# A change to a kernel

A Trainium2 kernel in raw Bass. Each change is traced through the code before it is run; then its result is given, and at the end why.

## The inputs

From the reference program:

~~~python
D_MODEL = 2048
BATCH = 1
SEQ = 256
DEPTH = 1
N_META = 16
BLOCK = 128
PAD = BLOCK - N_META
MIX_W = D_MODEL
GROUP_W = MIX_W // 4
SSM_W = GROUP_W
SSM_H = 16
SSM_G = SSM_W // SSM_H
SSM_P = 64
ML_HEADS = 4
ML_DH = GROUP_W // ML_HEADS
ML_CONV = 4
FX_HEADS = 4
FX_DH = GROUP_W // FX_HEADS
POOL_WINDOWS = (2, 4, 8, 16)
POOL_GW = GROUP_W // len(POOL_WINDOWS)
D_FF = 4 * D_MODEL
EPS = 1e-6
NEG = -1e30
IN_SPLIT = (SSM_W, GROUP_W, GROUP_W, GROUP_W, GROUP_W, ML_HEADS, ML_HEADS, GROUP_W, GROUP_W, GROUP_W, FX_HEADS, GROUP_W)
IN_COLS = sum(IN_SPLIT)
F32 = jnp.float32
_first_inputs = first_inputs
_narrow_inputs = first_inputs
DEPTH_2 = 2
MLA_HEADS = 8
MLA_NOPE_DIM = 128
MLA_ROPE_DIM = 64
MLA_V_DIM = 128
Q_LORA_RANK = 512
KV_LORA_RANK = 256
MLA_WIDTH = MLA_HEADS * MLA_V_DIM
RET_HEADS = 8
RET_QK_DIM = 128
RET_V_DIM = 128
RET_WIDTH = RET_HEADS * RET_V_DIM
RET_CHUNK = 128
MIX_WIDTH = MLA_WIDTH + RET_WIDTH
D_FF_2 = 4 * D_MODEL
Q_BLOCK = 128
def setup_inputs(seed=0):
    out = dict(first_inputs(seed))
    for name, value in second_inputs(seed + 1).items():
        if name != "x":
            out[name + "_2"] = value
    return out
def setup_inputs(seed=0):
    import zlib
    import numpy as np
    out = dict(_drawn_inputs(seed))
    spreads = {}
    factors = {'attn_norm_2': 8.0,
     'q_norm_2': 8.0,
     'kv_norm_2': 8.0,
     'w_uq_2': 4.157,
     'beta_attn_2': 64.0,
     'beta_ret_2': 8.0,
     'mlp_norm_2': 8.0,
     'final_norm_2': 7.726}
    for name, (base, spread) in spreads.items():
        noise = np.random.default_rng([zlib.crc32(name.encode()), seed]).standard_normal(out[name].shape)
        drawn = base * np.exp(spread * noise) if base else spread * noise
        out[name] = __import__('jax').numpy.asarray(drawn.astype(out[name].dtype))
    for name, factor in factors.items():
        out[name] = (out[name] * factor).astype(out[name].dtype)
    return out
~~~

## The kernel

This version passes the check below. Parts that the changes do not touch are left out, as marked.

~~~python
import math
from contextlib import ExitStack
import numpy as np
import concourse.bass as bass
from concourse import mybir
F32 = mybir.dt.float32
F32R = mybir.dt.float32r
I32 = mybir.dt.int32
ALU = mybir.AluOpType
ACT = mybir.ActivationFunctionType
AX = mybir.AxisListType
P = 128
# ... lines 13 to 17 left out
META = 16
L = META + SEQ
# ... lines 20 to 29 left out
TAPS = 4
SSM_G, SSM_H, SSM_P = 32, 16, 64
ST = SSM_G * SSM_P // P
# ... lines 33 to 35 left out
T_U, T_MQ, T_MK, T_MV, T_MO, T_FQ, T_FK, T_FV, T_PU = range(0, 36, 4)
# ... lines 37 to 45 left out
V_PRE_MIX, V_PRE_FFN, V_LAM_RE, V_LAM_IM, V_LOG_DT, V_D, V_GLU_B, V_CONV, V_ML_G, V_POOL = (
# ... lines 47 to 49 left out
V_ALL = V_LAYER + DEPTH2 * V_PER_LAYER
# ... lines 51 to 79 left out
STAGES = dict(
    first_norm=dict(ss=1, rsr=1, xn=2, tr=KD, trhi=KD, xt=KD), w_in1=dict(quad=10, tile=18, evA=36),
    w_out=dict(quad=5, half=1), post=dict(sq=RT, ssum=RT, ss=RT, mo0=CHUNKS, resid0=CHUNKS, resid=CHUNKS),
    pre_ffn=NORM, up=dict(quad=16, tile=48, uph=64, upd=64), down=dict(quad=16, sth=64, stl=64, half=1),
    col=dict(col=1), pre_attn=NORM, w_in2a=dict(quad=4, evA=4, evD=4, half=1),
    w_in2b=dict(quad=4, evA=4, evD=4, half=1), w_in2c=dict(quad=2, evA=2, evD=2, half=1),
    lora_norm=dict(ss=1, rsr=1, tr=3, trhi=3, xt=3), w_uq=dict(quad=1, evA=3, evD=3, half=1),
    w_ukv=dict(quad=1, evA=4, evD=4), rope=dict(rope=2),
# ... lines 88 to 91 left out
PROJECTED = {0: (COL_U, T_U), 2: (COL_FQ, T_FQ), 3: (COL_FQ + 512, T_FK), 4: (COL_FQ + 1024, T_FV),
             5: (COL_MQ, T_MQ), 6: (COL_MQ + 512, T_MK), 7: (COL_PU, T_PU), 8: (COL_MQ + 1024, T_MV),
             9: (COL_MQ + 1536, T_MO)}
LAST = 9
def tiles_before(q):
    return 0 if q == 0 else 4 * (q - 1)
# ... lines 98 to 131 left out
def build(nc, A, out, place, n_const):
    with ExitStack() as ctx:
# ... lines 134 to 139 left out
        xT1 = sb("xT", [P, KD, 2, L], F32R)
        xT = xT1[:, :, :, :].rearrange("p k s t -> p (k s t)")[:, 0:KD * 2 * SEQ].rearrange(
            "p (k n) -> p k n", k=KD)
        under = nc.alloc_sbuf_tensor_at("under_xT", [P, KD * 2 * L], F32, offset=xT_at)
# ... lines 144 to 147 left out
        big = sb("big", [P, 16384])
        small = sb("small", [P, 2048])
        cst = sb("cst", [P, n_const])
        cols = sb("cols", [P, V_ALL])
# ... lines 152 to 172 left out
        pT = carve(big, 0, 36, L)
        WORK = 36 * L
        bur, bui, st1, st2, st3, st4 = [carve(big, WORK + 2 * L * i, 2, L) for i in range(2, 8)]
        prm = carve(big, WORK + 16 * L, 15, ST)
        yT = carve(big, WORK + 16 * L + 24 * ST, UT, SEQ)
        load_b = carve(big, WORK, 2, ST, SSM_H)
        bbar = carve(big, WORK + 512, 2, ST, SSM_H)
        zb = carve(big, WORK + 1024, 2, ST, 32)
        load_c = carve(big, WORK + 2048, 2, UT, P)
        Bt = carve(small, 0, 2, UT, P)
        Ct = carve(small, 1024, 2, ST, 32)
# ... lines 184 to 190 left out
        graw = carve(big, WORK + 16 * L + 24 * ST + UT * SEQ, 3, L)
        qkc = pT[:, T_MQ:T_MQ + 8, :]
        tok = slice(META, L)
        flat_x = x[:, :, :].rearrange("p r n -> p (r n)")
        rot = [[carve(flat_x, 2 * L * (2 * i + c), 2, L) for c in range(2)] for i in range(2)]
        rt1 = carve(flat_x, 9 * L, 2, L)
        v1M = carve(flat_x, 11 * L, HEADS1, DH + 1)
        vfM = carve(flat_x, 11 * L + 516, HEADS1, DH)
        gcol = carve(flat_x, 11 * L + 1028, 24)
        em = carve(flat_x, 11 * L + 1052, RT, HEADS1)
        hst = carve(flat_x, 11 * L + 1060, 8)
        gbias = carve(flat_x, 11 * L + 1068, 3)
        ones = carve(flat_x, 11 * L + 1071, 1)
        FINE, COARSE = 16, L // 16
        fine_c, fine_s = [carve(under_stage, ST * FINE * i, ST, FINE) for i in range(2)]
        coarse_c, coarse_s = [carve(under_stage, 2 * ST * FINE + ST * COARSE * i, ST, COARSE) for i in range(2)]
        dbl = [carve(under_stage, 2 * ST * (FINE + COARSE) + ST * FINE // 2 * i, ST, FINE // 2) for i in range(4)]
        soft_f = carve(under_stage, 2 * ST * (FINE + COARSE), 2, L)
# ... lines 209 to 211 left out
        colrow = [carve(big, 8192, P), carve(big, WORK + 16 * L + 15 * ST, P)]
        dt_rows = big[V_LOG_DT:V_LOG_DT + ST, 8448:8450]
# ... lines 214 to 229 left out
        top_row = carve(rope_cs, 0, L)
# ... lines 231 to 236 left out
        names = ["raw0", "raw1", "raw2", "raw3", "rawg0", "rawg1", "rawg2", "rawg3",
                 "ar", "bct", "bt", "bu", "bur", "col", "cols", "cpy", "ct", "cv1", "cv2", "dS", "em", "evA",
# ... lines 239 to 245 left out
        sig = {n: ctx.enter_context(nc.semaphore(n)) for n in names}
# ... lines 247 to 250 left out
        def _(sp):
# ... lines 252 to 272 left out
            with nc.allow_non_contiguous_dma(reason="vectors"):
# ... lines 274 to 284 left out
                vector(V_CONV, A["ml_conv_w"].rearrange("o t (k n) -> (o t k) n", n=P))
# ... lines 286 to 302 left out
            for u in range(4):
                sp.wait_ge(sig["lo"], 4 * (Q + 1) + u - 3)
                tile = raw[:, u, 0:4 * P].rearrange("p (k n) -> p k n", k=4)
                for (c0, at, width), loaded in zip(GATES, ("raw", "rawg", "rawh")):
# ... lines 307 to 369 left out
        def _(pe):
# ... lines 371 to 474 left out
            pe.wait_ge(sig["cols"], 1)
# ... lines 476 to 481 left out
            def project(q, after={}, first=False):
                for u in range(4):
                    pair, half = divmod(u, 2)
                    need_panel(Q + q, u)
                    for j in range(2):
                        if half == 0:
                            if q == 2 and pair == j == 0:
                                pe.wait_ge(sig["evG"], len(GATES))
                            before = tiles_before(q) + 2 * pair + j - 1
                            if before > 0:
                                pe.wait_ge(sig["evA"], before)
                        for kk in range(8):
# ... lines 494 to 496 left out
                            last = three(psum(j, L), whi[:, u % 2, c:c + P], wlo[:, u % 2, c:c + P], k,
# ... lines 498 to 508 left out
            def gates():
                for u in range(4):
                    need_panel(Q + GATE_STAGE, u)
                    if u == 0:
                        pe.wait_ge(sig["evA"], 3)
                    for kk in range(4):
                        k, c = 4 * u + kk, kk * P
                        last = three(psum(0, L), whi[:, u % 2, c:c + P], wlo[:, u % 2, c:c + P], k, k == 0, k == KD - 1)
# ... lines 517 to 530 left out
            def b_u(s):
                a, half = divmod(s, 2)
                if half == 0:
                    pe.wait_ge(sig["evA"], a + 1)
                pe.wait_ge(sig["yev"], s + 2)
                for jj in range(2):
                    q = slice(64 * half + 32 * jj, 64 * half + 32 * jj + 32)
                    for c in range(2):
                        last = mm(psum(2 + 2 * jj + c, L), Bt[q, c, a, :], pT[q, T_U + a, :], start=True, stop=True)
# ... lines 540 to 548 left out
            def values_in(t, bank):
                for r in range(RT):
                    tr(psum(bank, P, at=r * P), pT[:, t, META + r * P:META + (r + 1) * P], ident)
                tr(psum(bank, P, META, at=SEQ), pT[:, t, 0:META], ident).then_inc(sig["vtr"], 1)
# ... lines 553 to 561 left out
            def fox_scores(h):
                if h == 0:
                    pe.wait_ge(sig["evA"], tiles_before(4))
                    pe.wait_ge(sig["cols"], 2)
# ... lines 566 to 569 left out
                for r in range(RT):
                    keys = META + (r + 1) * P
                    c0 = r * (META + P)
                    mm(psum(6, keys, at=c0), pT[:, T_FQ + h, META + r * P:META + (r + 1) * P],
                       pT[:, T_FK + h, 0:keys], start=True, stop=False)
                    last = mm(psum(6, keys, at=c0), select[:, h, :], graw[0:HEADS1, 2, 0:keys], start=False, stop=True)
                last.then_inc(sig["fsc"], 1)
            def fox_values_in(h):
# ... lines 578 to 581 left out
                if h < 2:
                    pe.wait_ge(sig["evA"], tiles_before(4) + 2)
                else:
                    pe.wait_ge(sig["evA"], tiles_before(5))
# ... lines 586 to 593 left out
            def fox_values(h):
                pe.wait_ge(sig["ft"], h + 1)
                v = [pT[:, T_FV + h, r * P:r * P + P] for r in range(RT)]
# ... lines 597 to 599 left out
            def ml_values_in(h):
                if h == 0:
                    pe.wait_ge(sig["fmix"], HEADS1)
                    pe.wait_ge(sig["evA"], tiles_before(LAST))
# ... lines 604 to 629 left out
            def pool_mix():
                pe.wait_ge(sig["ld_pw"], 16)
                pe.wait_ge(sig["pl"], 1)
                for g in range(4):
                    last = mm(psum(4 + g // 2, SEQ, at=SEQ * (g % 2)), pool_w[:, g, :], pT[:, T_PU + g, tok], start=True, stop=True)
                last.then_inc(sig["pw"], 1)
            def ml_scores(h):
# ... lines 637 to 642 left out
                mm(psum(6, P, at=SEQ), qkc[:, 4 + h, META + P:L], qkc[:, h, META + P:L], start=True, stop=True)
                mm(psum(7, SEQ, META), qkc[:, 4 + h, 0:META], qkc[:, h, tok], start=True, stop=True)
                mm(psum(7, SEQ, at=SEQ), select[:, h, :], top_row[0:HEADS1, tok], start=True, stop=True).then_inc(sig["msc"], 1)
            def ml_out(h):
                pe.wait_ge(sig["sm"], h + 1)
                n = DH + 1
                v = pT[:, T_MV + h, 0:2 * n].rearrange("p (r n) -> p r n", r=RT)
# ... lines 650 to 678 left out
            def mix_free(half, r):
                if (half, r) == (0, 0):
                    pe.wait_ge(sig["evA"], STAGES["w_in1"]["evA"])
                if (half, r) == (0, 1):
                    pe.wait_ge(sig["yev"], ST // 2 + 2)
# ... lines 684 to 727 left out
            with pe.Fori(0, DEPTH2) as layer:
# ... lines 729 to 731 left out
                def copied(ev):
                    return lambda r, n: pe.wait_ge(sig["evD" if r else "evA"], ev["evD" if r else "evA"] + n + 1)
# ... lines 734 to 739 left out
                def latents():
                    pe.wait_ge(sig["evA"], b["evA"] + 4)
# ... lines 742 to 786 left out
                def head_transposes(i):
                    if i == 0:
                        pe.wait_ge(sig["rope"], rope["rope"] + 1)
                        pe.wait_ge(sig["evA"], evk["evA"] + 2)
# ... lines 791 to 810 left out
                def head_scores(i):
                    pe.wait_ge(sig["evT"], at["evT"] + i + 1)
                    if i == 0:
                        pe.wait_ge(sig["evA"], evk["evA"] + 4)
# ... lines 815 to 878 left out
        def _(act):
# ... lines 880 to 922 left out
            def up(then, extra={}):
                at = st.stage("up")
                Q, t0, u0 = at["quad"], at["tile"], at["upd"]
                def tiles(g, bank, first=False):
# ... lines 927 to 935 left out
                quad(Q + 1, D, {1: lambda: tiles(0, 0, first=True), **extra})
                with act.Fori(1, 8) as i:
                    quad(Q + 2 * i, D, {1: lambda: tiles(2 * i - 1, 4)})
                    quad(Q + 2 * i + 1, D, {1: lambda: tiles(2 * i, 0)})
                return lambda: tiles(15, 4)
# ... lines 941 to 985 left out
            def rows_hi(k0, k1):
                act.wait_ge(sig["cols"], 1)
                for k in range(k0, k1):
                    act.wait_ge(sig["tr"], first["tr"] + k + 1)
                    fn(xT1[:, k, 0, :], psum(4 + k % 4, L), ACT.Copy, scale=cols[:, V_PRE_MIX + k:V_PRE_MIX + k + 1])\
# ... lines 991 to 994 left out
            def tiles(q, pair):
                n = tiles_before(q) // 2 + pair
                for j in range(2):
# ... lines 998 to 1001 left out
                    act.copy(pT[:, PROJECTED[q][1] + 2 * pair + j, :], psum(j, L)).then_inc(sig["evA"], 1)
            def gate_tiles():
                act.wait_ge(sig["pan"], 4 * (Q + GATE_STAGE) + 4)
                for j, (c0, q, width) in enumerate(GATES):
                    act.copy(graw[0:HEADS1, j, :], ps[q:q + HEADS1, 0, 0:L]).then_inc(sig["evG"], 1)
# ... lines 1007 to 1016 left out
            def late_columns():
                act.wait_ge(sig["cpy2"], 1)
                act.copy(cols[:, P:V_ALL], psum(6, V_ALL - P)).then_inc(sig["cols"], 1)
# ... lines 1020 to 1022 left out
            def values_out(t, h, bank, width, into, intoM):
                act.wait_ge(sig["vtr"], h + 1)
                act.copy(pT[:, t, 0:2 * width].rearrange("p (r n) -> p r n", r=RT)[:, :, 0:DH],
# ... lines 1026 to 1041 left out
            def fox_out(h):
                act.wait_ge(sig["fv"], h + 1)
                act.copy(pT[:, T_FQ + h, tok], psum(7, SEQ)).then_inc(sig["fmix"], 1)
            for u in range(4):
                if u == 0:
                    act.wait_ge(sig["cols"], 1)
                    fn(prm[:, 0, :], cols[:, V_LOG_DT:V_LOG_DT + ST], ACT.Exp).then_inc(sig["prm_a"], 1)
# ... lines 1049 to 1058 left out
                if u == 2:
                    tiles(U_STAGE, 0)
            for u in range(4):
# ... lines 1062 to 1064 left out
                if u == 0:
                    tiles(U_STAGE, 1)
            for q in range(2, LAST + 1):
# ... lines 1068 to 1073 left out
                else:
                    tiles(q - 1, 1)
# ... lines 1076 to 1082 left out
                if q == LAST:
                    act.wait_ge(sig["fmix"], HEADS1)
                    act.wait_ge(sig["s5rot"], ST // 2)
                    act.copy(stage[:, :, 0:SEQ], pT[:, T_FQ:T_FQ + 4, tok]).then_inc(sig["fxs"], 1)
# ... lines 1087 to 1093 left out
                tiles(q, 0)
# ... lines 1095 to 1115 left out
            def gate_z(j):
                act.wait_ge(sig["pan"], 4 * Q + (2, 3, 5, 6)[j])
                fn(sig_z[:, j, :], psum(4 + j % 2, SEQ, at=SEQ), ACT.Sigmoid, bias=cols[:, V_GLU_B + 4 + j:V_GLU_B + 5 + j])\
                    .then_inc(sig["zs"], 1)
            def high(k0, t0, done):
                act.copy(xT[:, k0:k0 + 4, 0:SEQ], pT[:, t0:t0 + 4, tok]).then_inc(sig[done], 1)
# ... lines 1122 to 1124 left out
            tiles(LAST, 1)
# ... lines 1126 to 1128 left out
            act.wait_ge(sig["cv1"], 1)
# ... lines 1130 to 1139 left out
            act.wait_ge(sig["evA"], STAGES["w_in1"]["evA"])
            fn(pT[:, T_MO:T_MO + 4, tok], pT[:, T_MO:T_MO + 4, tok], ACT.Sigmoid).then_inc(sig["sg"], 1)
# ... lines 1142 to 1169 left out
            pre, _, then = norm("pre_ffn", cols[:, V_PRE_FFN:V_PRE_FFN + KD], 12288, R_FFN)
            def sums_and_hi():
                post(sums, 4 * at["quad"] + 20, lambda r: 1.0, mix_bank, (2, 3))
                norm_hi(pre, cols[:, V_PRE_FFN:V_PRE_FFN + KD], banks=FIRST_BANKS)
# ... lines 1174 to 1181 left out
            with act.Fori(0, DEPTH2) as layer:
# ... lines 1183 to 1188 left out
                def banks_to(dst, width, scale=1.0):
                    for n, c0 in enumerate(range(0, width, 512)):
                        w = min(512, width - c0)
                        fn(dst[:, c0:c0 + w], psum(n, w), ACT.Copy, scale=scale).then_inc(sig["evA"], 1)
# ... lines 1193 to 1201 left out
                def latent_squares():
                    act.wait_ge(sig["evD"], a["evD"] + 2)
                    act.wait_ge(sig["evA"], a["evA"] + 2)
# ... lines 1205 to 1236 left out
                act.wait_ge(sig["evA"], c["evA"] + 2)
                for r in range(RT):
                    fn(proj[:, r, C_RG:W_IN2], proj[:, r, C_RG:W_IN2], ACT.Silu)
                def q_rows():
# ... lines 1241 to 1243 left out
                    for bank in Q_LEAVE[0]:
                        n = Q_BANKS[0].index(bank)
                        fn(flat[:, n * 512:(n + 1) * 512], psum(bank), ACT.Copy, scale=rs[:, R_Q:R_Q + 1])\
                            .then_inc(sig["evA"], 1)
                k = st.stage("w_ukv")
                quad(k["quad"], 1024, {1: q_rows})
                for half in range(2):
                    act.wait_ge(sig["pan"], 4 * k["quad"] + 2 * half + 2)
                    for n in range(2):
                        fn(kv[:, 0, 4 * half + 2 * n:4 * half + 2 * n + 2, :].rearrange("p h n -> p (h n)"),
                           psum(2 * half + n), ACT.Copy, scale=rs[:, R_KV:R_KV + 1]).then_inc(sig["evA"], 1)
# ... lines 1255 to 1330 left out
        def _(dve):
            st = Steps()
            tt, ts, stt, copy = dve.tensor_tensor, dve.tensor_scalar, dve.scalar_tensor_tensor, dve.tensor_copy
            MUL, ADD, SUB = ALU.mult, ALU.add, ALU.subtract
# ... lines 1335 to 1353 left out
            def norm_lo(at, gains, first=0, banks=range(KD // 2)):
                for b in banks:
                    dve.wait_ge(sig["trhi"], at["trhi"] + b + 1)
                    for j in range(2):
                        k = (first + 2 * b + j) % KD
                        last = stt(xT[:, k, SEQ:2 * SEQ], psum(b, SEQ, at=SEQ * j), gains[:, k:k + 1],
# ... lines 1360 to 1379 left out
            def up(then, extra={}):
                at = st.stage("up")
                Q, h0 = at["quad"], at["uph"]
                def tiles(g, bank):
                    for j in range(4):
                        dve.wait_ge(sig["uph"], h0 + 4 * g + j + 1)
                        tt(up_lo[:, j % 2, :], psum(bank + j, SEQ), up_lo[:, j % 2, :], ADD)
                        dve.drain()
                        stt(hT[:, bass.ds(4 * g + j, 1), :].rearrange("p o n -> p (o n)"), up_lo[:, j % 2, :], 0.0,
                            up_lo[:, j % 2, :], ALU.max, MUL).then_inc(sig["upd"], 1)
                quad(Q, D, then, begun=1)
                quad(Q + 1, D, {1: lambda: tiles(0, 0), **extra})
                with dve.Fori(1, 8) as i:
                    quad(Q + 2 * i, D, {1: lambda: tiles(2 * i - 1, 4)})
                    quad(Q + 2 * i + 1, D, {1: lambda: tiles(2 * i, 0)})
                return lambda: tiles(15, 4)
# ... lines 1396 to 1414 left out
            def add_to_x(name, at, pan, scale=None):
                st.stage(name)
                for r in range(RT):
                    complete(r, at, pan)
                    for n in range(CHUNKS):
                        c = slice(n * 512, (n + 1) * 512)
                        if scale:
                            last = stt(x[:, r, c], psum(4 * r + n), scale(r), x[:, r, c], MUL, ADD)
                        else:
                            last = tt(x[:, r, c], x[:, r, c], psum(4 * r + n), ADD)
                        if r:
                            last.then_inc(sig["resid"], 1)
            def post(gains_loaded, scale=None, bank_of=lambda r, n: 4 * r + n):
                at = st.stage("post")
                def total(r):
                    dve.wait_ge(sig["sq"], at["sq"] + r + 1)
                    dve.tensor_reduce(ss[:, R_POST + r:R_POST + r + 1], ss_parts[:, 4 * r:4 * r + 4], AX.X, ADD)\
# ... lines 1432 to 1443 left out
                def normed(r, n, s):
                    return stt(mo[:, r, chunk(n)], psum(bank_of(r, n)), s, gain[:, chunk(n)], MUL, MUL)
# ... lines 1446 to 1455 left out
                for n in range(CHUNKS):
# ... lines 1457 to 1460 left out
                    tt(x[:, 1, chunk(n)], x[:, 1, chunk(n)], mo[:, 1, chunk(n)], ADD).then_inc(sig["resid"], 1)
            dve.wait_ge(sig["ld_dt"], 16)
            copy(colrow[0][V_LOG_DT:V_LOG_DT + ST, :].rearrange("j (g p) -> j g p", g=2),
                 dt_rows.unsqueeze(2).to_broadcast([ST, 2, SSM_P])).then_inc(sig["dtr"], 1)
# ... lines 1465 to 1469 left out
            for c in (slice(0, D // 2), slice(D // 2, D)):
                for r in range(RT):
                    last = ts(x[:, r, c], x[:, r, c], rs[:, r:r + 1], None, MUL)
                last.then_inc(sig["xn"], 1)
                if c.start == 0:
                    dve.wait_ge(sig["cpy"], 1)
                    copy(cols[:, 0:P], psum(0, P)).then_inc(sig["cols"], 1)
            def rows_lo(k0, k1):
                for k in range(k0, k1):
                    dve.wait_ge(sig["trhi"], first["trhi"] + k + 1)
                    stt(xT1[:, k, 1, :], psum(4 + k % 4, L), cols[:, V_PRE_MIX + k:V_PRE_MIX + k + 1],
                        xT1[:, k, 0, :].bitcast(F32), MUL, SUB).then_inc(sig["xt"], 1)
            lam_re, lam_im = cols[:, V_LAM_RE:V_LAM_RE + ST], cols[:, V_LAM_IM:V_LAM_IM + ST]
            pr = lambda i: prm[:, i, :]
            def angles():
# ... lines 1485 to 1490 left out
                ts(pr(3), pr(4), 0.5, None, MUL).then_inc(sig["prm_b"], 1)
            def c_blocks():
                dve.wait_ge(sig["zeros"], 1)
                dve.wait_ge(sig["ct"], 1)
                for c in range(2):
                    blocks = psum(4 + c).rearrange("p (j g h) -> p j g h", j=ST, g=2)
                    for g in range(2):
                        q = slice(64 * g, 64 * g + 64)
                        last = ts(Ct[q, c, :, 16 * g:16 * g + 16], blocks[q, :, g, :], -1.0 if c else 1.0, None, MUL)
                last.then_inc(sig["yev"], 1)
            def first_power():
# ... lines 1502 to 1504 left out
                ts(pr(6), pr(6), -2.0, 1.0, MUL, ADD).then_inc(sig["prm_c"], 1)
            def powers():
# ... lines 1507 to 1512 left out
                ts(pr(8), pr(8), -1.0, None, ADD)
                tt(pr(10), pr(10), pr(11), ADD)
# ... lines 1515 to 1521 left out
                tt(pr(11), pr(11), pr(12), ADD)
                tt(pr(13), pr(13), pr(14), SUB)
                dve.drain()
                tt(pr(11), pr(11), pr(10), MUL)
                tt(pr(13), pr(13), pr(10), MUL)
                dve.drain()
            def b_blocks():
                dve.wait_ge(sig["ld_ssm"], 16 * N_SSM_LOADS)
                dve.wait_ge(sig["zeros"], 1)
                wide = lambda i: pr(i).unsqueeze(2).to_broadcast([P, ST, SSM_H])
                for c in range(2):
                    tt(bbar[:, 0, :, :], load_b[:, c, :, :], wide(11), MUL)
                    tt(bbar[:, 1, :, :], load_b[:, 1 - c, :, :], wide(13), MUL)
                    dve.drain()
                    for g in range(2):
                        q = slice(64 * g, 64 * g + 64)
                        tt(zb[q, c, :, 16 * g:16 * g + 16], bbar[q, 0, :, :], bbar[q, 1, :, :], ADD if c else SUB)
                    dve.drain()
                dve.engine_nop().then_inc(sig["zb"], 1)
            def b_rows():
                dve.wait_ge(sig["bt"], 1)
                copy(Bt[:, 0, :, :].rearrange("p a n -> p (a n)"), psum(6))
                copy(Bt[:, 1, :, :].rearrange("p a n -> p (a n)"), psum(7)).then_inc(sig["yev"], 1)
            def turn_back(s):
                rot_c, rot_s = rot[s % 2]
                dve.wait_ge(sig["s5rot"], s + 1)
                dve.wait_ge(sig["bu"], s + 1)
                both = ps[:, 2:6, 0:L].rearrange("p (j c) n -> p j c n", c=2)
                re, im = both[:, :, 0, :], both[:, :, 1, :]
                tt(st1, re, rot_c, MUL)
                tt(st2, im, rot_s, MUL)
                tt(st3, im, rot_c, MUL)
                tt(st4, re, rot_s, MUL)
                dve.drain()
                tt(bur, st1, st2, ADD)
                tt(bui, st3, st4, SUB)
            def scan(s):
                dve.drain()
                for jj in range(2):
                    decay_j = prm[:, 7, 2 * s + jj:2 * s + jj + 1].to_broadcast([P, L])
                    dve.tensor_tensor_scan(st1[:, jj, :], decay_j, bur[:, jj, :], 0.0, MUL, ADD)
                    dve.tensor_tensor_scan(st2[:, jj, :], decay_j, bui[:, jj, :], 0.0, MUL, ADD)
            def turn(s):
                rot_c, rot_s = rot[s % 2]
                dve.drain()
                tt(bur[:, :, 0:SEQ], st1[:, :, tok], rot_c[:, :, tok], MUL)
                tt(bui[:, :, 0:SEQ], st2[:, :, tok], rot_s[:, :, tok], MUL)
                tt(st3[:, :, 0:SEQ], st1[:, :, tok], rot_s[:, :, tok], MUL)
                tt(st4[:, :, 0:SEQ], st2[:, :, tok], rot_c[:, :, tok], MUL)
                dve.drain()
                tt(bur[:, :, 0:SEQ], bur[:, :, 0:SEQ], bui[:, :, 0:SEQ], SUB)
                dve.drain()
                tt(bui[:, :, 0:SEQ], st3[:, :, 0:SEQ], st4[:, :, 0:SEQ], ADD).then_inc(sig["yst"], 1)
            def y_rows(s):
                a, half = divmod(s, 2)
# ... lines 1577 to 1582 stand in the diff
                dve.memset(ones[:, 0:1], 1.0)
                for i in range(2):
                    f, b = graw[0:HEADS1, 1 + i, :], gbias[0:HEADS1, 1 + i:2 + i]
                    ts(f, f, b, 0.0, ADD, ALU.min)
                dve.drain()
                tt(graw[0:HEADS1, 1:3, :], graw[0:HEADS1, 1:3, :], soft_f[0:HEADS1, :, :], SUB)
                dve.drain()
                one = ones[0:HEADS1, 0:1].to_broadcast([HEADS1, L])
                dve.tensor_tensor_scan(soft_f[0:HEADS1, 1, :], one, graw[0:HEADS1, 2, :], 0.0, MUL, ADD)
                dve.tensor_tensor_scan(soft_f[0:HEADS1, 0, :], one, graw[0:HEADS1, 1, :], 0.0, MUL, ADD)
                dve.drain()
                ts(graw[0:HEADS1, 2, :], soft_f[0:HEADS1, 1, :], -(DH ** 0.5), None, MUL).then_inc(sig["g3f"], 1)
            def gate_tops():
                one = ones[0:HEADS1, 0:1].to_broadcast([HEADS1, L])
                ts(graw[0:HEADS1, 0, :], graw[0:HEADS1, 0, :], gbias[0:HEADS1, 0:1], None, ADD)
                dve.drain()
                tt(graw[0:HEADS1, 0, :], graw[0:HEADS1, 0, :], soft_f[0:HEADS1, 0, :], SUB)
                dve.drain()
                dve.tensor_tensor_scan(top_row[0:HEADS1, :], one, graw[0:HEADS1, 0, :], 0.0, MUL, ALU.max)
                dve.drain()
                tt(graw[0:HEADS1, 1, :], soft_f[0:HEADS1, 0, :], top_row[0:HEADS1, :], ADD).then_inc(sig["g3"], 1)
            def gate_columns():
                dve.wait_ge(sig["g4"], 1)
                copy(gcol[:, 0:8], psum(7, 8))
                copy(gcol[0:META, 8:12], psum(7, 4, META, at=8))
                copy(gcol[:, 12:20], psum(7, 8, at=12)).then_inc(sig["g5"], 1)
            fox_spans = ((0, META + P), (META + P, 416))
            def fox_tops(h):
                dve.wait_ge(sig["fsc"], h + 1)
                if h:
                    dve.wait_ge(sig["fx"], h)
                tt(fox_p, psum(6, 416), const("mask_fox"), ADD).then_inc(sig["fl"], 1)
                dve.drain()
                for r, (c0, c1) in enumerate(fox_spans):
                    dve.tensor_reduce(hl[:, h, 6 + r:7 + r], fox_p[:, c0:c1], AX.X, ALU.max)
                dve.drain()
                ts(hl[:, h, 0:RT], hl[:, h, 6:6 + RT], -(DH ** -0.5), None, MUL).then_inc(sig["fp"], 1)
            def fox_weights(h):
                dve.wait_ge(sig["fe"], h + 1)
                dve.reciprocal(hl[:, h, 4:4 + RT], hl[:, h, 2:2 + RT])
                dve.drain()
                for r, (c0, c1) in enumerate(fox_spans):
                    last = ts(fox_p[:, c0:c1], fox_p[:, c0:c1], hl[:, h, 4 + r:5 + r], None, MUL)
                last.then_inc(sig["fn"], 1)
            Q = st.stage("w_in1")["quad"]
            rows_lo(0, 4)
            quad(Q, D, {1: lambda: (rows_lo(4, 8), angles()), 2: lambda: (first_power(), rows_lo(8, KD)),
                        3: powers, 4: b_blocks})
            quad(Q + GATE_STAGE, 4 * P, {1: b_rows, 3: c_blocks})
            dve.wait_ge(sig["ld_cst2"], 16)
            for q in range(2, LAST + 1):
                s = q - 2
                split(Q + q, 0, D)
                if q - 5 in range(HEADS1):
                    fox_weights(q - 5)
                turn_back(s)
                split(Q + q, 1, D)
                scan(s)
                split(Q + q, 2, D)
                turn(s)
                split(Q + q, 3, D)
                if q == 2:
                    gate_sums()
                if q == 3:
                    gate_tops()
                if q == 4:
                    gate_columns()
# ... lines 1650 to 1655 stand in the diff
            last.then_inc(sig["yt"], 1)
            Q = st.stage("w_out")["quad"]
            def panel(n):
                width = D if MIX_PANELS[n][0] == "mix" else 1024
                dve.wait_ge(sig["hi"], 4 * Q + n + 1)
                tt(wlo[:, n % 2, 0:width], raw[:, n % 4, 0:width], whi[:, n % 2, 0:width].bitcast(F32), SUB)\
                    .then_inc(sig["lo"], 1)
            def pool_out():
                dve.wait_ge(sig["pw"], 1)
                dve.wait_ge(sig["cols"], 2)
                for g in range(4):
                    last = ts(pT[:, T_PU + g, tok], psum(4 + g // 2, SEQ, at=SEQ * (g % 2)),
                              cols[:, V_POOL + g:V_POOL + g + 1], None, MUL)
                last.then_inc(sig["pm"], 1)
            mask = const("mask_ml")
            def ml_args(h):
                dve.wait_ge(sig["msc"], h + 1)
                if h:
                    dve.wait_ge(sig["nv"], h)
                top = psum(7, SEQ, at=SEQ)
                tt(att[:, 0:SEQ], top, mask[:, 0:SEQ], ADD)
                tt(att[:, SEQ:384], top[:, P:SEQ], mask[:, SEQ:384], ADD)
                copy(attM[0:META, :], top[0:META, :]).then_inc(sig["ar"], 1)
            def ml_weights(h):
                dve.wait_ge(sig["wm"], h + 1)
                stt(att, psum(6, 384), DH ** -0.5, att, MUL, MUL)
                stt(attM[0:META, :], psum(7, SEQ, META), DH ** -0.5, attM[0:META, :], MUL, MUL).then_inc(sig["sm"], 1)
            def ml_rows(h):
                dve.wait_ge(sig["nv"], h + 1)
                o = psum(6, 2 * (DH + 1)).rearrange("p (r n) -> p r n", r=RT)
                m = HEADS1 + h
                dve.tensor_reduce(hl[:, m, 0:RT], o[:, :, DH:DH + 1], AX.X, ALU.max, apply_absolute_value=True)
                dve.drain()
                tt(hl[:, m, 0:RT], hl[:, m, 0:RT], em[:, :, h], ALU.max)
                dve.drain()
                dve.reciprocal(hl[:, m, 2:2 + RT], hl[:, m, 0:RT])
                dve.drain()
                for r in range(RT):
                    last = ts(hnat[:, r, h, :], o[:, r, 0:DH], hl[:, m, 2 + r:3 + r], None, MUL)
                last.then_inc(sig["nh"], 1)
            def glu_out(j):
                dve.wait_ge(sig["zs"], j + 1)
                stt(yT[:, j, :], psum(4 + j % 2, SEQ), cols[:, V_GLU_B + j:V_GLU_B + j + 1], sig_z[:, j, :], ADD, MUL)\
                    .then_inc(sig["mix"], 1)
            def low(k0, source, high, done):
                dve.wait_ge(sig[high], 1)
                tt(xT[:, k0:k0 + 4, SEQ:2 * SEQ], source, xT[:, k0:k0 + 4, 0:SEQ].bitcast(F32), SUB).then_inc(sig[done], 1)
            panel(0)
            pool_out()
            low(4, yT, "gsh", "gst")
            dve.wait_ge(sig["vev"], 2 * HEADS1)
            dve.memset(pT[:, T_MV:T_MV + 4, 0:2 * (DH + 1)].rearrange("p h (r n) -> p h r n", r=RT)[:, :, :, DH:DH + 1], 1.0)
            dve.memset(v1M[0:META, :, DH:DH + 1], 1.0)
# ... lines 1709 to 1715 left out
            low(12, pT[:, T_PU:T_PU + 4, tok], "pxs", "pxl")
# ... lines 1717 to 1742 left out
            dve.tensor_reduce(hst, square, AX.X, ADD).then_inc(sig["mst"], 1)
# ... lines 1744 to 1746 left out
            tt(flat, flat, hst.unsqueeze(2).to_broadcast([P, 8, DH]), MUL).then_inc(sig["hn"], 1)
# ... lines 1748 to 1750 left out
            for h in range(HEADS1):
                last = stt(pT[:, T_MO + h, tok], psum(6 + h // 2, SEQ, at=SEQ * (h % 2)), cols[:, V_ML_G + h:V_ML_G + h + 1],
                           pT[:, T_MO + h, tok], MUL, MUL)
            last.then_inc(sig["mlx"], 1)
            low(4, pT[:, T_MO:T_MO + 4, tok], "mxs", "mxl")
            for n in range(11, 20):
                panel(n)
            def rope_angles():
# ... lines 1759 to 1761 left out
                for r in range(RT):
                    ts(rsin[:, r, :], const("inv"), pos_f[:, r:r + 1], None, MUL)
# ... lines 1764 to 1766 left out
                ts(rcos[:, :, :], rsin[:, :, :], 0.5, None, MUL).then_inc(sig["rot"], 1)
            def rope_cosines():
# ... lines 1769 to 1771 left out
                ts(rcos[:, :, :], rcos[:, :, :], -2.0, 1.0, MUL, ADD)
            post(1, bank_of=mix_bank)
            then = norm("pre_ffn", cols[:, V_PRE_FFN:V_PRE_FFN + KD], R_FFN, 2, "up", rope_angles)
# ... lines 1775 to 1777 left out
            with dve.Fori(0, DEPTH2) as layer:
                st.enter(layer)
                st.stage("col")
                copy(lcol[:, :], cols[:, bass.ds(layer * V_PER_LAYER + V_LAYER, V_PER_LAYER)]).then_inc(sig["col"], 1)
                dve.drain()
                then = norm("pre_attn", lcol[:, V_ATTN:V_ATTN + KD], R_ATTN, 1, "w_in2a")
                def banks_to(dst, width, scale=None):
                    for n, c0 in enumerate(range(0, width, 512)):
# ... lines 1786 to 1788 left out
                        else:
                            last = ts(dst[:, c0:c0 + w], psum(4 + n, w), scale, None, MUL)
# ... lines 1791 to 1802 left out
                def latents_lo(banks, place):
                    for n in banks:
                        dve.wait_ge(sig["trhi"], lora["trhi"] + n + 1)
                        for j in range(2):
                            i = (2 * n + j) % 4
                            last = stt(place[:, i, SEQ:2 * SEQ], psum(LATENT_BANKS[n], SEQ, at=SEQ * j),
# ... lines 1809 to 1822 left out
                def q_rows():
                    dve.wait_ge(sig["pan"], 4 * q["quad"] + 4)
                    flat = qn[:, 1, :, :].rearrange("p h n -> p (h n)")
                    for bank in Q_LEAVE[1]:
                        n = Q_BANKS[1].index(bank)
                        ts(flat[:, n * 512:(n + 1) * 512], psum(bank), rs[:, R_Q + 1:R_Q + 2], None, MUL).then_inc(sig["evD"], 1)
                k = st.stage("w_ukv")
                quad(k["quad"], 1024, {1: q_rows})
                for half in range(2):
                    dve.wait_ge(sig["pan"], 4 * k["quad"] + 2 * half + 2)
                    for n in range(2):
                        ts(kv[:, 1, 4 * half + 2 * n:4 * half + 2 * n + 2, :].rearrange("p h n -> p (h n)"),
# ... lines 1835 to 1838 left out
                def scores(i):
# ... lines 1840 to 1848 left out
                    if i < 8:
                        dve.wait_ge(sig["wr"], at["wr"] + i + 1)
                        stt(s_[:, 0:SEQ], psum(bank, SEQ), RET_SCALE, decay[:, i % 2, :], MUL, MUL)
                        stt(s_[:, SEQ:384], psum(bank, P, at=SEQ), RET_SCALE, decay[:, i % 2, 0:P], MUL, MUL).then_inc(sig["dS"], 1)
                    else:
                        tt(s_, psum(bank, 384), const("mask_mla"), ADD).then_inc(sig["dS"], 1)
# ... lines 1855 to 1858 left out
                        ts(hl[:, m, 0:RT], hl[:, m, 6:6 + RT], -MLA_SCALE, None, MUL).then_inc(sig["nb"], 1)
# ... lines 1860 to 1877 left out
                dve.tensor_reduce(ss[:, R_MLA:R_MLA + RT], gstat[:, 3, :].rearrange("p (r h) -> p r h", r=RT), AX.X, ADD)\
# ... lines 1879 to 1882 left out
                for r in range(RT):
                    last = ts(qn[:, r, :, 0:DN], qn[:, r, :, 0:DN], rs[:, R_MLA + r:R_MLA + r + 1], None, MUL)
# ... lines 1885 to 1896 left out
            for r in range(RT):
                for c in (slice(0, D // 2), slice(D // 2, D)):
                    stt(mo[:, r, c], x[:, r, c], rs[:, r:r + 1], gain[:, c], MUL, MUL).then_inc(sig["fin"], 1)
        @block.gpsimd
        def _(pool):
            st = Steps()
            tt, ts = pool.tensor_tensor, pool.tensor_scalar
            MUL, ADD, SUB = ALU.mult, ALU.add, ALU.subtract
            with nc.allow_non_contiguous_dma(reason="vectors and small blocks"):
                first = P + 1
                pool.dma_start(cst[:, 0:first], A["constants"][:, 0:first]).then_inc(sig["ld_cst"], 16)
                for c, part in enumerate(("re", "im")):
                    b = A[f"ssm_b_{part}"].rearrange("o g p h -> (o g p) h").rearrange("(j q) h -> q j h", q=P)
                    pool.dma_start(load_b[:, c, :, :], b).then_inc(sig["ld_ssm"], 16)
                    cc = A[f"ssm_c_{part}"].rearrange("o g h p -> (o g h) p").rearrange("(a q) p -> q a p", q=P)
                    for d in range(2):
                        pool.dma_start(load_c[:, c, :, 64 * d:64 * d + 64], cc).then_inc(sig["ld_ssm"], 16)
                for r in range(RT):
                    pool.dma_start(pos_i[:, r:r + 1], A["positions_2"][0, r * P:(r + 1) * P].unsqueeze(1)).then_inc(sig["ld_pos"], 16)
                pool.memset(zb, 0.0)
                pool.memset(Ct, 0.0).then_inc(sig["zeros"], 1)
                pool.dma_start(cst[:, first:n_const], A["constants"][:, first:n_const]).then_inc(sig["ld_cst2"], 16)
                pool.dma_start(pool_w, A["pool_w"].rearrange("o g c d -> c (o g) d")).then_inc(sig["ld_pw"], 16)
                def doubled(table_c, table_s, at):
                    n = 1
                    while n < FINE:
                        cn, sn = [t[:, :, at + n - 1:at + n].to_broadcast([P, ST, n]) for t in (table_c, table_s)]
                        d = [v[:, :, 0:n] for v in dbl]
                        pool.drain()
                        tt(d[0], table_c[:, :, at:at + n], cn, MUL)
                        tt(d[1], table_s[:, :, at:at + n], sn, MUL)
                        tt(d[2], table_s[:, :, at:at + n], cn, MUL)
                        tt(d[3], table_c[:, :, at:at + n], sn, MUL)
                        pool.drain()
                        tt(table_c[:, :, at + n:at + 2 * n], d[0], d[1], SUB)
                        tt(table_s[:, :, at + n:at + 2 * n], d[2], d[3], ADD)
                        n *= 2
                def powers():
                    pool.memset(coarse_c[:, :, 0:1], 1.0)
                    pool.memset(coarse_s[:, :, 0:1], 0.0)
                    pool.tensor_copy(fine_c[:, :, 0], prm[:, 6, :])
                    pool.tensor_copy(fine_s[:, :, 0], prm[:, 5, :])
                    doubled(fine_c, fine_s, 0)
                    pool.drain()
                    pool.tensor_copy(coarse_c[:, :, 1:2], fine_c[:, :, FINE - 1:FINE])
                    pool.tensor_copy(coarse_s[:, :, 1:2], fine_s[:, :, FINE - 1:FINE])
                    doubled(coarse_c, coarse_s, 1)
                    pool.drain()
                def rotations(s):
                    rot_c, rot_s = [v.rearrange("p j (k b) -> p j k b", b=FINE) for v in rot[s % 2]]
                    t = rt1.rearrange("p j (k b) -> p j k b", b=FINE)
                    pair = slice(2 * s, 2 * s + 2)
                    fc, fs = [v[:, pair, :].unsqueeze(2).to_broadcast([P, 2, COARSE, FINE]) for v in (fine_c, fine_s)]
                    cc, cs = [v[:, pair, :].unsqueeze(3).to_broadcast([P, 2, COARSE, FINE]) for v in (coarse_c, coarse_s)]
                    if s >= 2:
                        pool.wait_ge(sig["yst"], s - 1)
                    tt(rot_c, cc, fc, MUL)
                    tt(t, cs, fs, MUL)
                    tt(rot_s, cs, fc, MUL)
                    pool.drain()
                    tt(rot_c, rot_c, t, SUB)
                    pool.drain()
                    tt(t, cc, fs, MUL)
# ... lines 1960 to 1980 stand in the diff
                    for step in range(g + 1):
                        to = rt1[:, step % 2, :]
                        tt(to[:, 2 * n - 1:L], source[:, 2 * n - 1:L], source[:, n - 1:L - n], ADD)
                        pool.drain()
                        source, n = to, 2 * n
                    mean = rt1[:, (g + 1) % 2, tok]
                    ts(mean, source[:, tok], 1.0 / WINDOWS[g], None, MUL)
                    pool.drain()
                    return tt(u[:, tok], mean, u[:, tok], SUB)
# ... lines 1990 to 2005 stand in the diff
                    pool.drain()
                last.then_inc(sig["pl"], 1)
                pool.wait_ge(sig["fxs"], 1)
                tt(stage[:, :, SEQ:2 * SEQ], pT[:, T_FQ:T_FQ + 4, tok], stage[:, :, 0:SEQ].bitcast(F32), SUB).then_inc(sig["fxl"], 1)
                def first_panels(name, n=1):
                    Q = st.stage(name)["quad"]
                    pool.wait_ge(sig["lo"], 4 * Q)
                    for u in range(n):
                        pool.wait_ge(sig["hi"], 4 * Q + u + 1)
                        tt(wlo[:, u, :], raw[:, u, :], whi[:, u, :].bitcast(F32), SUB).then_inc(sig["lo"], 1)
                for name in ("first_norm", "w_in1", "w_out"):
                    st.stage(name)
                def gains(src):
                    pool.dma_start(gain, src.rearrange("o n -> (o n)").partition_broadcast(P)).then_inc(sig["ld_gain"], 16)
                pool.wait_ge(sig["yps"], ST // 2)
                gains(A["g_post_mix"])
                pool.wait_ge(sig["mxl"], 1)
                pool.dma_start(x[:, :, :], A["x"][0].rearrange("(r p) n -> p r n", p=P)).then_inc(sig["ld_xr"], 16)
                def add_first(at):
                    for n in range(CHUNKS):
                        pool.wait_ge(sig["mo0"], at["mo0"] + n + 1)
                        c = slice(n * 512, (n + 1) * 512)
                        tt(x[:, 0, c], x[:, 0, c], mo[:, 0, c], ADD).then_inc(sig["resid0"], 1)
                at = st.stage("post")
                st.stage("pre_ffn")
                first_panels("up")
                pool.wait_ge(sig["ld_xr"], 16)
                add_first(at)
                pool.wait_ge(sig["resid"], CHUNKS)
                gains(A["g_post_ffn"])
                st.stage("down")
                add_first(st.stage("post"))
                def rotate(head, half, cos, sin, t1, t2):
                    x1, x2 = head[..., 0:half], head[..., half:2 * half]
                    tt(t1, x1, sin, MUL)
                    tt(t2, x2, sin, MUL)
                    pool.drain()
                    tt(x1, x1, cos, MUL)
                    tt(x2, x2, cos, MUL)
                    pool.drain()
                    tt(x1, x1, t2, SUB)
                    last = tt(x2, x2, t1, ADD)
                    pool.drain()
                    return last
                wide = lambda v, r, n, o, m: v[:, r, o:o + m].unsqueeze(1).to_broadcast([P, n, m])
                with pool.Fori(0, DEPTH2) as layer:
                    st.enter(layer)
                    for name in ("col", "pre_attn"):
                        st.stage(name)
                    first_panels("w_in2a")
                    b = st.stage("w_in2b")
                    for name in ("w_in2c", "lora_norm"):
                        st.stage(name)
                    q = st.stage("w_uq")
                    st.stage("w_ukv")
                    rope, heads, mixed = st.stage("rope"), st.stage("heads"), st.stage("mixed")
                    pool.wait_ge(sig["evA"], b["evA"] + 2)
# ... lines 2063 to 2070 left out
                    pool.wait_ge(sig["evA"], q["evA"] + 3)
# ... lines 2072 to 2079 left out
                    over = lambda v: v.unsqueeze(2).to_broadcast([P, HEADS2, P])
                    def totals(dst):
                        n = P // 4
                        while n:
                            pool.drain()
                            to = sq[:, :, :, 0:n] if n > 1 else dst
                            last = tt(to, sq[:, :, :, 0:n], sq[:, :, :, n:2 * n], ADD)
# ... lines 2087 to 2089 left out
                    tt(sq[:, :, :, 0:64], ret[:, :, :, 0:64], ret[:, :, :, 64:P], ADD)
                    totals(means)
                    pool.drain()
                    ts(gstat[:, 0, :], gstat[:, 0, :], 1.0 / P, None, MUL)
# ... lines 2094 to 2100 left out
                    tt(sq[:, :, :, 0:64], sq[:, :, :, 0:64], sq[:, :, :, 64:P], ADD)
# ... lines 2102 to 2144 left out
~~~

## The check

Each version is built for the chip and then run in the instruction-level simulator with its race detector on. The run must end, and the outputs must be finite and agree with the reference within bounds. A version can fail by a data race, a semaphore race, a deadlock, NaN or inf, wrong values, a read of memory that it has not written, or a refusal by the build. The simulator fills memory that was never written with NaN and refuses most reads of bytes that still belong to an earlier tile.

## Change 1, to the kernel above

~~~diff
--- before.py
+++ after.py
@@ -1577,6 +1577,24 @@
                 dve.wait_ge(sig["yps"], s + 1)
                 q = slice(64 * half, 64 * half + 64)
                 copy(yT[q, a, :], ps[q, 2, 0:SEQ]).then_inc(sig["yev"], 1)
+            def convolve(tiles):
+                dve.wait_ge(sig["evA"], tiles_before(5) + tiles[-1] + 1)
+                u = [pT[:, T_MQ + m, :] for m in tiles]
+                acc = [(st3, st4)[i // 2][:, i % 2, :] for i in range(len(tiles))]
+                tap = lambda m, back: cols[:, V_CONV + 8 * (TAPS - 1 - back) + m:V_CONV + 8 * (TAPS - 1 - back) + m + 1]
+                dve.drain()
+                for m, v, a in zip(tiles, u, acc):
+                    dve.memset(a[:, 0:1], 0.0)
+                    ts(a[:, 1:L], v[:, 0:L - 1], tap(m, 1), None, MUL)
+                for back in (2, 3):
+                    dve.drain()
+                    for m, v, a in zip(tiles, u, acc):
+                        stt(a[:, back:L], v[:, 0:L - back], tap(m, back), a[:, back:L], MUL, ADD)
+                dve.drain()
+                for m, v, a in zip(tiles, u, acc):
+                    last = stt(v, v, tap(m, 0), a, MUL, ADD)
+                dve.drain()
+                return last
             def gate_sums():
                 dve.wait_ge(sig["evG"], len(GATES))
                 dve.wait_ge(sig["g2"], 1)
@@ -1650,6 +1668,12 @@
                 if q - 4 in range(HEADS1):
                     fox_tops(q - 4)
                 y_rows(s)
+                if q == 6:
+                    convolve((0, 1))
+                if q == 7:
+                    convolve((2, 3, 4))
+                if q == 8:
+                    convolve((5, 6, 7)).then_inc(sig["cv1"], 1)
             dve.drain()
             for a in range(UT):
                 last = stt(yT[:, a, :], pT[:, T_U + a, tok], cols[:, V_D + a:V_D + a + 1], yT[:, a, :], MUL, ADD)
@@ -1960,21 +1984,6 @@
                     pool.drain()
                     tt(rot_s, rot_s, t, ADD).then_inc(sig["s5rot"], 1)
                     pool.drain()
-                def convolve(m):
-                    u, acc, term = pT[:, T_MQ + m, :], rt1[:, 0, :], rt1[:, 1, :]
-                    tap = lambda back: cols[:, V_CONV + 8 * (TAPS - 1 - back) + m:V_CONV + 8 * (TAPS - 1 - back) + m + 1]                        .to_broadcast([P, L - back])
-                    pool.memset(acc[:, 0:1], 0.0)
-                    tt(acc[:, 1:L], u[:, 0:L - 1], tap(1), MUL)
-                    for back in (2, 3):
-                        tt(term[:, back:L], u[:, 0:L - back], tap(back), MUL)
-                        pool.drain()
-                        tt(acc[:, back:L], acc[:, back:L], term[:, back:L], ADD)
-                        pool.drain()
-                    tt(term, u, tap(0), MUL)
-                    pool.drain()
-                    last = tt(u, acc, term, ADD)
-                    pool.drain()
-                    return last
                 def window_means(g):
                     u, n = pT[:, T_PU + g, :], 1
                     source = u
@@ -1990,16 +1999,8 @@
                 pool.wait_ge(sig["prm_c"], 1)
                 powers()
                 pool.wait_ge(sig["tr"], STAGES["first_norm"]["tr"])
-                for s in range(6):
+                for s in range(ST // 2):
                     rotations(s)
-                for m in range(8):
-                    if m == 2:
-                        rotations(6)
-                    if m == 5:
-                        rotations(7)
-                    pool.wait_ge(sig["evA"], tiles_before(5) + m + 1)
-                    last = convolve(m)
-                last.then_inc(sig["cv1"], 1)
                 pool.wait_ge(sig["evA"], tiles_before(8))
                 for g in range(4):
                     last = window_means(g)
~~~

### Trace

1. The diff, hunk by hunk.
 - Hunk 1 adds `convolve(tiles)` on DVE. It reads `pT[:, T_MQ + m, :]` and `cols` taps, uses `st3`/`st4` as accumulators, and waits on `evA`.
 - Hunk 2 calls it at the end of loop trips q = 6, 7, 8 with tiles (0,1), (2,3,4), (5,6,7). The last call increments `cv1`.
 - Hunk 3 removes the Pool `convolve(m)`, which used `rt1`.
 - Hunk 4 makes Pool run `rotations(s)` for s = 0..7 in a row (ST = 32*64/128 = 16, ST//2 = 8). It drops Pool's `evA` waits 17..24 and Pool's `cv1` increment.

2. Do the wait values name the right tiles? `tiles_before(5)` = 16. ACT copies in order with `.then_inc(sig["evA"], 1)`: stage 0 gives 1..4, q=2 gives 5..8, q=3 9..12, q=4 13..16, q=5 (T_MQ) 17..20, q=6 (T_MK = T_MQ + 4) 21..24. The new waits are 16+1+1 = 18, 16+4+1 = 21 and 16+7+1 = 24. Each covers exactly the highest tile used: m=1 is the 18th, m=4 the 21st, m=7 the 24th. Only ACT raises `evA`, in one order, so no other increment can meet the wait early.

3. Can these waits close a cycle? At q=6 DVE has finished `split(Q + 6, 0..3)`, `turn(4)`, `fox_tops(2)` and `y_rows(4)` before waiting for 18. Tiles 17 and 18 are from ACT's `tiles(5, 0)` at its q=5 trip, which waits for panels of stage 5. At q=7 the wait for 21 needs `tiles(5, 1)` and `tiles(6, 0)`, issued in ACT's q=6 trip; DVE has given the splits of stages 6 and 7, the `fp` of h=3, and in the same trip `fox_weights(2)`. At q=8 the wait for 24 needs `tiles(6, 1)`, in ACT's q=7 trip. PE's own waits agree: `project(7)` starts with `before` = 24 + 0 - 1 = 23 on `evA`, so PE needed tile 23 before finishing stage 7. The printed waits leave every target behind DVE's position, so no cycle appears.

4. Are the accumulators free? `acc` indexes `(st3, st4)[i // 2][:, i % 2, :]`: i=0 is st3 row 0, i=1 st3 row 1, i=2 st4 row 0. Three tiles at most, in bounds of [P, 2, L]. Their last reader is `tt(bui[:, :, 0:SEQ], st3..., st4..., ADD)` in `turn(s)`, on DVE. `convolve` issues `dve.drain()` before its first memset, so that read is over. PE takes results from `bur`/`bui`, which `convolve` leaves alone. The next writer is `turn_back(s + 1)`, and `convolve` ends with `dve.drain()` after the last read of `a`.

5. Could another buffer share the bytes of st3/st4 between `y_rows(s)` and `turn_back(s+1)`? st3 starts at WORK + 12L = WORK + 3264 and st4 ends at WORK + 16L = WORK + 4352, where `prm` starts. `load_c` covers WORK + 2048 to 3072, so it stops short. The carve of `fox_p` is left out. However, `fox_p` written by `fox_tops` at q is rescaled by `fox_weights` at q+1 and handed to another engine through `fn`, while `turn_back` immediately rewrites all of st3/st4 with no wait that covers that engine's read. Sharing would already collide there, so `fox_p` lies elsewhere.

6. Hazards inside `convolve`. The Trainium skill (VectorE page) states that a same-engine read-after-write is not made safe by the pipeline flush alone.
 - Memset of `a[:, 0:1]` and `ts` into `a[:, 1:L]` touch disjoint bytes.
 - A drain stands before back=2 and again before back=3, so each `stt(... a[:, back:L] ...)` reads finished data. Input and output of `a` are the same range, element for element.
 - A drain stands before `stt(v, v, tap(m, 0), a, MUL, ADD)`. The shifted reads `v[:, 0:L - back]` are over before `v` is overwritten, and this final form reads and writes the same index.
 
 No unordered pair remains among tiles of one call, since each has its own `v` and `a`.

7. Is the result the same? For column 0: 0 + u0*tap0. For column 1: u0*tap1 + u1*tap0. For column 5: u4*tap1 + u3*tap2 + u2*tap3 + u5*tap0. The removed code gave `acc` over the same ranges plus `term` = u*tap(0). The tap index `V_CONV + 8 * (TAPS - 1 - back) + m` is unchanged, with offsets 0..31 for m 0..7. All eight tiles are taken once: 2 + 3 + 3.

8. Does DVE see `cols` there? Was the late part needed? The exact offsets are left out. From the printed name order and the widths used (16, 16, 16, 16, 16, 4, 8, 32, 4), V_CONV comes to 92 and ends at 124, with V_POOL at 128. That matches `pool_out` waiting for `cols` 2. Columns 0:P are written by DVE's own `copy(cols[:, 0:P], psum(0, P))`, with many DVE drains between it and q=6. The bytes are written and ordered.

9. Operand legality. `ts` with a [P,1] pointer scalar and `stt` with one are the forms used in `pool_out`, `rows_lo` and `post`. All operands start at partition 0, so the two SBUF inputs share a quadrant and the different-quadrant hang condition cannot apply. No PSUM operand is involved.

10. `cv1`. `last` is the stt for m = 7, and `.then_inc` attaches to it although a drain was issued after it. Tiles 0..4 ended behind drains; 5 and 6 precede 7 in DVE's FIFO. ACT's `act.wait_ge(sig["cv1"], 1)` comes after `tiles(LAST, 1)`, and the count of 1 is reached once, by one instruction. Did the old Pool increment carry anything else? It implied `rotations(7)`, hence `yst` ≥ 6. The new one comes at s=6, after `turn(6)`, so it implies `yst` ≥ 7. The completion of rotations(7) is waited for separately: `act.wait_ge(sig["s5rot"], ST // 2)` guards the `stage` copy over the tables, and `turn_back(7)` waits `s5rot` 8.

11. Pool. `rotations(6)` waits `yst` ≥ 5 and `rotations(7)` waits 6, from `if s >= 2: pool.wait_ge(sig["yst"], s - 1)`. That frees rot[0] after `turn(4)` and rot[1] after `turn(5)`, as with s=2 waiting 1. `rt1` is Pool's own, and each rotation ends with `pool.drain()`, so `window_means` rewrites a quiet buffer. Its `evA` wait of `tiles_before(8)` = 28 covers T_PU by itself. Nothing in the window means reads T_MQ..T_MK, so the vanished `evA` waits take no needed order with them.

12. Weighing. No fault was met. The riskiest new access is the use of `st3`/`st4` between `turn(s)` and `turn_back(s + 1)`, closed by the `dve.drain()` at the head and the one before `return last`. The next risk is the `evA` waits, closed by step 3. Left-out lines of ACT and PE that consume `cv1` or `cv2` leave a small remainder. The forecast is a pass.

Verdict before the run: it passes the check (chance of passing: 91 in 100).

### Result

The version passed the check. It also gave the right result on a Trainium2 chip.

## Why change 1 passed

A near version failed with a data race:

~~~text
RaceCondition: Single-core race (core 0)
WRITE(big) without proper synchronization with prior op READ(big) which is DVE instruction #300, but this WRITE is only synchronized with DVE instructions through #299.
Prior Instruction I-10194 : DVE TensorScalarPtr out=[dt.float32@big_set+2448:[[16384, 128], [1, 272]]] in=[dt.float32@big_set+2448:[[16384, 128], [1, 272]], dt.float32@cols_set+121:[[240, 128], [1, 1]], dt.float32@big_set+13056:[[16384, 128], [1, 272]]] op0=AluOpType.mult reverse0=False op1=AluOpType.add reverse1=False apply_transpose=False is_tensor_scalar_addr=False is_scalar_tensor_tensor=True is_tensor_tensor_scan=False negate_second_output=False 
[cut]
~~~

From that version to this one:

~~~diff
--- before.py
+++ after.py
@@ -1594,4 +1594,5 @@
                 for m, v, a in zip(tiles, u, acc):
                     last = stt(v, v, tap(m, 0), a, MUL, ADD)
+                dve.drain()
                 return last
             def gate_sums():
~~~

The easiest break is the reuse of `st3`/`st4` as accumulators. The next trip's `turn_back` rewrites them, and only the `dve.drain()` before `return last` always separates that rewrite from the reads in `stt(v, v, tap(m, 0), a, MUL, ADD)`.

The near version lacks exactly this line. Its message names the read: `big_set+2448` is 9 × 272, tile T_MQ + 5. `cols_set+121` is 92 + 24 + 5, the tap for m = 5. `big_set+13056` is 9792 + 12 × 272, row 0 of `st3`. That is the first final `stt` of `convolve((5, 6, 7))` at q = 8.

The writer is cut off. It is likely `tt(st3, im, rot_c, MUL)` in `turn_back(7)`. After q = 6 and q = 7, the next trip runs `fox_weights(2)` and `fox_weights(3)`, whose `dve.drain()` stands before `turn_back`. At q = 9, `q - 5` is 4, outside `range(HEADS1)`, so no printed drain comes between.

The rule comes from the message: a write after a DVE read counts as ordered only through a synchronisation, here through #299 and not #300. If the writer is the `turn_back(7)` line, this holds even between two instructions of DVE's own queue.

The trace in hindsight. The forecast was right. Step 4 decided it: it named `turn_back(s + 1)` as the next writer of `st3`/`st4` and the closing `dve.drain()` as the guard, and step 12 ranked this first. The near run confirms that choice. 

Step 8 inferred V_CONV = 92 from left-out offsets; `cols_set+121` confirms it. Step 5 rested on the left-out carve of `fox_p`, and step 3 on partly left-out ACT and PE waits. The pass settles the doubts about a cycle and about consumers of `cv1` in the simulator, and the chip run also gave the right result. The trace did not notice that `fox_weights` drains earlier trips, which makes q = 9 the exposed one.

To carry over. When work moved onto an engine borrows that engine's scratch at the end of a loop trip, check for a drain between its last read and the next trip's first write. Check the trip where a conditional helper holding a drain is no longer called.
